# MoE overflow path: expert-bias seeding, gate rows and output accumulation, with the first overflow block split into an up half and a down half under two conditionals

A Trainium2 kernel in Tile, reviewed for correctness before it was run.

## The reference

~~~python
import math
import jax, jax.numpy as jnp
from jax import lax
import numpy as np
D_MODEL = 1024
BATCH = 1
SEQ = 256
DEPTH = 1
CHUNK = 64
Q_BLOCK = 128
ATT_WIDTH = D_MODEL // 2
ATT_HEAD_DIM = 64
ATT_HEADS = ATT_WIDTH // (2 * ATT_HEAD_DIM)
LRU_WIDTH = D_MODEL - ATT_WIDTH
LRU_BLOCKS = 8
LRU_BLOCK_DIM = LRU_WIDTH // LRU_BLOCKS
LRU_C = 8.0
CONV_WIDTH = 4
IN_COLS = 3 * ATT_WIDTH + 2 * LRU_WIDTH
N_EXPERTS = 32
TOP_K = 4
D_EXPERT = D_MODEL
SWIGLU_LIMIT = 7.0
SWIGLU_ALPHA = 1.702
EXPERT_BLOCK = 256
ALPHA = (2.0 * DEPTH) ** 0.25
BETA = (8.0 * DEPTH) ** -0.25
LN_EPS = 1e-5
SUBLN_EPS = 1e-5
kernel_name = "hybrid_diffattn_rglru_moe_deepnorm"
def layer_norm(x, g, b):
    xf = x.astype(jnp.float32)
    mu = jnp.mean(xf, axis=-1, keepdims=True)
    var = jnp.mean(jnp.square(xf - mu), axis=-1, keepdims=True)
    y = (xf - mu) * lax.rsqrt(var + LN_EPS) * g.astype(jnp.float32) + b.astype(jnp.float32)
    return y.astype(x.dtype)
def alibi_slopes(n):
    return jnp.asarray([2.0 ** (-8.0 * (i + 1) / n) for i in range(n)], dtype=jnp.float32)
def diff_attention(q, k, v, lam, subln_g, lam_init):
    B, S = q.shape[0], q.shape[1]
    nb = S // Q_BLOCK
    f32 = jnp.float32
    qf = (q.astype(f32) * (ATT_HEAD_DIM ** -0.5)).reshape(
        B, nb, Q_BLOCK, ATT_HEADS, 2, ATT_HEAD_DIM).transpose(1, 0, 3, 4, 2, 5)
    kf = k.astype(f32).transpose(0, 2, 3, 1, 4)
    vf = v.astype(f32).transpose(0, 2, 1, 3)
    slopes = alibi_slopes(ATT_HEADS)
    kpos = jnp.arange(S)
    def block(args):
        qb, bi = args
        qpos = bi * Q_BLOCK + jnp.arange(Q_BLOCK)
        s = jnp.einsum('bhmqd,bhmkd->bhmqk', qb, kf)
        dist = jnp.abs(qpos[:, None] - kpos[None, :]).astype(f32)
        bias = -slopes[:, None, None] * dist
        allowed = (kpos[None, :] // CHUNK) <= (qpos[:, None] // CHUNK)
        s = jnp.where(allowed, s + bias[None, :, None], -jnp.inf)
        p = jax.nn.softmax(s, axis=-1)
        a = p[:, :, 0] - lam * p[:, :, 1]
        return jnp.einsum('bhqk,bhkd->bhqd', a, vf)
    o = lax.map(block, (qf, jnp.arange(nb)))
    o = o.transpose(1, 0, 3, 2, 4).reshape(B, S, ATT_HEADS, 2 * ATT_HEAD_DIM)
    o = o * lax.rsqrt(jnp.mean(jnp.square(o), axis=-1, keepdims=True) + SUBLN_EPS)
    o = o * subln_g.astype(f32) * (1.0 - lam_init)
    return o.reshape(B, S, ATT_WIDTH)
def rg_lru_branch(xb, gb, conv_w, conv_b, w_a, b_a, w_x, b_x, lru_lambda):
    B, S = xb.shape[0], xb.shape[1]
    f32 = jnp.float32
    xc = lax.conv_general_dilated(
        xb, conv_w.astype(xb.dtype)[:, None, :], window_strides=(1,),
        padding=[(CONV_WIDTH - 1, 0)], dimension_numbers=('NWC', 'WIO', 'NWC'),
        feature_group_count=LRU_WIDTH)
    xc = xc.astype(f32) + conv_b.astype(f32)
    xh = xc.reshape(B, S, LRU_BLOCKS, LRU_BLOCK_DIM)
    r = jax.nn.sigmoid(jnp.einsum('bsnc,ncd->bsnd', xh, w_a.astype(f32)) + b_a.astype(f32)).reshape(B, S, LRU_WIDTH)
    i = jax.nn.sigmoid(jnp.einsum('bsnc,ncd->bsnd', xh, w_x.astype(f32)) + b_x.astype(f32)).reshape(B, S, LRU_WIDTH)
    log_a = -LRU_C * r * jax.nn.softplus(-lru_lambda.astype(f32))
    a = jnp.exp(log_a)
    u = jnp.sqrt(-jnp.expm1(2.0 * log_a)) * (i * xc)
    def combine(left, right):
        a1, b1 = left
        a2, b2 = right
        return a1 * a2, a2 * b1 + b2
    _, h = lax.associative_scan(combine, (a, u), axis=1)
    return (h * jax.nn.gelu(gb.astype(f32))).astype(xb.dtype)
def clamped_swiglu(h):
    x_glu = jnp.minimum(h[..., ::2], SWIGLU_LIMIT)
    x_lin = jnp.clip(h[..., 1::2], -SWIGLU_LIMIT, SWIGLU_LIMIT)
    return x_glu * jax.nn.sigmoid(SWIGLU_ALPHA * x_glu) * (x_lin + 1.0)
def moe(x, w_router, b_router, w_gu, b_gu, w_down, b_down):
    B, S, D = x.shape
    T = B * S
    A = T * TOP_K
    xt = x.reshape(T, D)
    logits = (xt @ w_router).astype(jnp.float32) + b_router.astype(jnp.float32)
    top_v, top_e = lax.top_k(logits, TOP_K)
    gates = jax.nn.softmax(top_v, axis=-1)
    flat_e = top_e.reshape(A)
    flat_tok = jnp.repeat(jnp.arange(T, dtype=jnp.int32), TOP_K)
    flat_g = gates.reshape(A)
    order = jnp.argsort(flat_e)
    sorted_e = flat_e[order]
    counts = jnp.bincount(flat_e, length=N_EXPERTS)
    starts = jnp.cumsum(counts) - counts
    padded = (counts + EXPERT_BLOCK - 1) // EXPERT_BLOCK * EXPERT_BLOCK
    pends = jnp.cumsum(padded)
    pstarts = pends - padded
    dest = pstarts[sorted_e] + (jnp.arange(A) - starts[sorted_e])
    num_blocks = (A + N_EXPERTS * (EXPERT_BLOCK - 1) + EXPERT_BLOCK - 1) // EXPERT_BLOCK
    R = num_blocks * EXPERT_BLOCK
    row_tok = jnp.zeros((R,), jnp.int32).at[dest].set(flat_tok[order])
    row_gate = jnp.zeros((R,), jnp.float32).at[dest].set(flat_g[order])
    block_e = jnp.minimum(
        jnp.searchsorted(pends, jnp.arange(num_blocks) * EXPERT_BLOCK, side='right'), N_EXPERTS - 1)
    def expert_block(args):
        tok, g, e = args
        xb = xt[tok]
        h = xb @ w_gu[e] + b_gu[e]
        y = clamped_swiglu(h) @ w_down[e] + b_down[e]
        return y * g[:, None].astype(y.dtype)
    ys = lax.map(expert_block, (row_tok.reshape(num_blocks, EXPERT_BLOCK),
                                row_gate.reshape(num_blocks, EXPERT_BLOCK), block_e))
    out = jax.ops.segment_sum(ys.reshape(R, D), row_tok, num_segments=T)
    return out.reshape(B, S, D).astype(x.dtype)
def setup_inputs(seed: int = 0) -> dict:
    key = jax.random.key(seed)
    ks = jax.random.split(key, 32)
    f32 = jnp.float32
    L = DEPTH
    nrm = lambda k, s, sc: jax.random.normal(k, s, f32) * sc
    x = jax.random.normal(ks[0], (BATCH, SEQ, D_MODEL), f32)
    ln0_g = 1.0 + nrm(ks[1], (D_MODEL,), 0.02)
    ln0_b = nrm(ks[2], (D_MODEL,), 0.02)
    w_in = nrm(ks[3], (L, D_MODEL, IN_COLS), D_MODEL ** -0.5)
    col_scale = jnp.ones((IN_COLS,), f32).at[2 * ATT_WIDTH:3 * ATT_WIDTH].set(BETA)
    w_in = w_in * col_scale
    conv_w = nrm(ks[4], (L, CONV_WIDTH, LRU_WIDTH), CONV_WIDTH ** -0.5)
    conv_b = nrm(ks[5], (L, LRU_WIDTH), 0.01)
    w_rg_a = nrm(ks[6], (L, LRU_BLOCKS, LRU_BLOCK_DIM, LRU_BLOCK_DIM), LRU_BLOCK_DIM ** -0.5)
    b_rg_a = nrm(ks[7], (L, LRU_BLOCKS, LRU_BLOCK_DIM), 0.01)
    w_rg_x = nrm(ks[8], (L, LRU_BLOCKS, LRU_BLOCK_DIM, LRU_BLOCK_DIM), LRU_BLOCK_DIM ** -0.5)
    b_rg_x = nrm(ks[9], (L, LRU_BLOCKS, LRU_BLOCK_DIM), 0.01)
    u = jax.random.uniform(ks[10], (L, LRU_WIDTH), f32, 0.9, 0.999)
    s = u ** (1.0 / LRU_C)
    lru_lambda = jnp.log(s) - jnp.log1p(-s)
    lam_q1 = nrm(ks[11], (L, ATT_HEAD_DIM), 0.1)
    lam_k1 = nrm(ks[12], (L, ATT_HEAD_DIM), 0.1)
    lam_q2 = nrm(ks[13], (L, ATT_HEAD_DIM), 0.1)
    lam_k2 = nrm(ks[14], (L, ATT_HEAD_DIM), 0.1)
    subln_g = 1.0 + nrm(ks[15], (L, 2 * ATT_HEAD_DIM), 0.02)
    w_out = nrm(ks[16], (L, D_MODEL, D_MODEL), BETA * D_MODEL ** -0.5)
    ln1_g = 1.0 + nrm(ks[17], (L, D_MODEL), 0.02)
    ln1_b = nrm(ks[18], (L, D_MODEL), 0.02)
    w_router = nrm(ks[19], (L, D_MODEL, N_EXPERTS), D_MODEL ** -0.5)
    b_router = nrm(ks[20], (L, N_EXPERTS), 0.01)
    w_gu = nrm(ks[21], (L, N_EXPERTS, D_MODEL, 2 * D_EXPERT), BETA * D_MODEL ** -0.5)
    b_gu = nrm(ks[22], (L, N_EXPERTS, 2 * D_EXPERT), 0.01)
    w_down = nrm(ks[23], (L, N_EXPERTS, D_EXPERT, D_MODEL), BETA * D_EXPERT ** -0.5)
    b_down = nrm(ks[24], (L, N_EXPERTS, D_MODEL), 0.01)
    ln2_g = 1.0 + nrm(ks[25], (L, D_MODEL), 0.02)
    ln2_b = nrm(ks[26], (L, D_MODEL), 0.02)
    return {"x": x, "ln0_g": ln0_g, "ln0_b": ln0_b, "w_in": w_in,
            "conv_w": conv_w, "conv_b": conv_b, "w_rg_a": w_rg_a, "b_rg_a": b_rg_a,
            "w_rg_x": w_rg_x, "b_rg_x": b_rg_x, "lru_lambda": lru_lambda,
            "lam_q1": lam_q1, "lam_k1": lam_k1, "lam_q2": lam_q2, "lam_k2": lam_k2,
            "subln_g": subln_g, "w_out": w_out, "ln1_g": ln1_g, "ln1_b": ln1_b,
            "w_router": w_router, "b_router": b_router, "w_gu": w_gu, "b_gu": b_gu,
            "w_down": w_down, "b_down": b_down, "ln2_g": ln2_g, "ln2_b": ln2_b}
def reference(x, ln0_g, ln0_b, w_in, conv_w, conv_b, w_rg_a, b_rg_a, w_rg_x, b_rg_x,
              lru_lambda, lam_q1, lam_k1, lam_q2, lam_k2, subln_g, w_out, ln1_g, ln1_b,
              w_router, b_router, w_gu, b_gu, w_down, b_down, ln2_g, ln2_b):
    B, S, _ = x.shape
    f32 = jnp.float32
    x = layer_norm(x, ln0_g, ln0_b)
    for l in range(DEPTH):
        lam_init = 0.8 - 0.6 * math.exp(-0.3 * l)
        proj = x @ w_in[l]
        q, k, v, xl, gl = jnp.split(
            proj, [ATT_WIDTH, 2 * ATT_WIDTH, 3 * ATT_WIDTH, 3 * ATT_WIDTH + LRU_WIDTH], axis=-1)
        q = q.reshape(B, S, ATT_HEADS, 2, ATT_HEAD_DIM)
        k = k.reshape(B, S, ATT_HEADS, 2, ATT_HEAD_DIM)
        v = v.reshape(B, S, ATT_HEADS, 2 * ATT_HEAD_DIM)
        lam = (jnp.exp(jnp.sum(lam_q1[l].astype(f32) * lam_k1[l].astype(f32)))
               - jnp.exp(jnp.sum(lam_q2[l].astype(f32) * lam_k2[l].astype(f32))) + lam_init)
        att = diff_attention(q, k, v, lam, subln_g[l], lam_init).astype(x.dtype)
        rec = rg_lru_branch(xl, gl, conv_w[l], conv_b[l], w_rg_a[l], b_rg_a[l],
                            w_rg_x[l], b_rg_x[l], lru_lambda[l])
        mixed = jnp.concatenate([att, rec], axis=-1) @ w_out[l]
        x = layer_norm(ALPHA * x + mixed, ln1_g[l], ln1_b[l])
        ffn = moe(x, w_router[l], b_router[l], w_gu[l], b_gu[l], w_down[l], b_down[l])
        x = layer_norm(ALPHA * x + ffn, ln2_g[l], ln2_b[l])
    return x
_drawn_inputs = setup_inputs
def setup_inputs(seed=0):
    import zlib
    import numpy as np
    out = dict(_drawn_inputs(seed))
    spreads = {}
    factors = {'conv_b': 4.69,
     'b_rg_a': 200.0,
     'b_rg_x': 200.0,
     'lam_k1': 3.06,
     'lam_q2': 2.98,
     'lam_k2': 3.97,
     'subln_g': 6.578,
     'b_router': 15.41,
     'b_gu': 26.181,
     'b_down': 8.0,
     'ln2_g': 21.995,
     'ln2_b': 22.011}
    for name, (base, spread) in spreads.items():
        noise = np.random.default_rng([zlib.crc32(name.encode()), seed]).standard_normal(out[name].shape)
        drawn = base * np.exp(spread * noise) if base else spread * noise
        out[name] = __import__('jax').numpy.asarray(drawn.astype(out[name].dtype))
    for name, factor in factors.items():
        out[name] = (out[name] * factor).astype(out[name].dtype)
    return out
~~~

## The kernel before

This version passed the check below.

Parts that the change does not touch are left out, as marked.

~~~python
import math
from contextlib import ExitStack
import concourse.bass as bass
import concourse.tile as tile
from concourse import mybir
from concourse._compat import with_exitstack
from concourse.masks import make_identity
F32 = mybir.dt.float32
F32R = mybir.dt.float32r
I32 = mybir.dt.int32
AF = mybir.ActivationFunctionType
OP = mybir.AluOpType
AX = mybir.AxisListType
ENG = mybir.EngineType
P = 128
D = 1024
T = 256
NT = T // P
KT = D // P
H = 4
NE = 32
CAP = 64
OCAP = 32
ALPHA = 2.0 ** 0.25
EPS = 1e-5
LAM_INIT = 0.8 - 0.6 * math.exp(-0.0)
BIG = 1e30
BIGGEST = 3.4028234663852886e38
NW1 = 6
LATE = 13
NPRE = 4
SLOTS = (0, 0, 0, 0, 2, 1, 0, 4, 0, 5)
NH = 6
NU = 4
NOF = (T - CAP) // OCAP
FIN = (10, 12)
WARM = 9
SB = 4
LOP = ((0, 2, 3), (1, 3), (1, 3), (0, 1, 3), (0, 1, 2, 3), (0, 2), (1,))
RING = 1024
TKW = dict(schedule_with_timeline_sim=True)
GROUPS = [[e, e + 1] for e in range(0, NE, 2)]
@with_exitstack
def trunk(ctx, tc, x, ln0_g, ln0_b, w_in, conv_w, conv_b, w_rg_a, b_rg_a, w_rg_x, b_rg_x,
# ... lines 45 to 48 left out
    V, A, PE, G, SP = nc.vector, nc.scalar, nc.tensor, nc.gpsimd, nc.sync
    PSUM = bass.MemoryType.PSUM
    keep = ctx.enter_context(tc.tile_pool(name="keep", bufs=1))
    wpool = ctx.enter_context(tc.tile_pool(name="wpool", bufs=NW1, reuse_waits="tile"))
    sb, sa, sr = ExitStack(), ExitStack(), ExitStack()
    pb = sb.enter_context(tc.tile_pool(name="pb", bufs=1, side="right"))
    pr = sr.enter_context(tc.tile_pool(name="pr", bufs=1, side="right"))
    pa = sa.enter_context(tc.tile_pool(name="pa", bufs=1))
    s1p, s2p = ExitStack(), ExitStack()
    psp = s1p.enter_context(tc.tile_pool(name="psp", bufs=4, space=PSUM, side="right"))
    pss = s2p.enter_context(tc.tile_pool(name="pss", bufs=2, space=PSUM))
# ... lines 60 to 62 left out
    def ps1(name):
        return psp.tile([P, 512], F32, tag="ps", name=name)
    def ps2(name):
        return pss.tile([P, 2, 512], F32, tag="sc", name=name)
    acc = [keep.tile([P, D], F32, name=f"acc{t}") for t in range(NT)]
    def kunit(t, name, shape=(P, D)):
        return keep.tile(list(shape), F32, tag=f"K{t}", name=name)
    def unit(tag, name, shape=(P, 4, T), dtype=F32):
        return pa.tile(list(shape), dtype, tag=tag, name=name)
    def wtile(name, pool=0):
        return (wpool, *wpool2)[pool].tile([P, 4096], F32, tag=f"w{pool}", name=name)
# ... lines 74 to 97 left out
    tmps = [pa.tile([P, 2, T], F32, tag="s", bufs=SB, name=f"xn{k2}") for k2 in range(SB)]
# ... lines 99 to 105 left out
    distm = pa.tile([P, 384], F32, name="distm")
    lamt = pa.tile([1, 6, 64], F32, tag="s", bufs=SB, name="lamt")
    lamr, lam2 = lamt[:, 0:4], lamt[:, 4:6]
    rows_d = pa.tile([16, P], F32, tag="rows", name="rows_d")
    rows_c = pa.tile([32, P], F32, tag="rows", name="rows_c")
    rows_1 = keep.tile([16, P], F32, name="rows_1")
    row_s = pa.tile([1, P], F32, name="row_s")
# ... lines 113 to 140 left out
    wr = pb.tile([P, KT, NE], F32, name="wr")
    SP.dma_start(wr.rearrange("p (d j) e -> p d (j e)", j=2), w_router[0].rearrange("(d p j) e -> p d (j e)", p=P, j=2))
    br = pb.tile([1, NE], F32, name="br")
    SP.dma_start(br, b_router)
    bgu = pa.tile([P, 2, 512], F32, tag="atto", name="bgu")
    bgs = [keep.tile([P, 512], F32R, name=f"bgu{i}") for i in range(2)]
# ... lines 147 to 152 left out
    W = {}
# ... lines 154 to 176 left out
    ident = keep.tile([P, P], F32, name="ident")
    make_identity(nc, ident)
    warm = keep.tile([P, 1], F32, name="warm")
    eps_t = keep.tile([P, 1], F32, name="eps_t")
    V.memset(eps_t, EPS)
    zero_t = keep.tile([P, 1], F32, name="zero_t")
    V.memset(zero_t, 0.0)
    A.activation(warm, eps_t, AF.Sqrt)
    ones = keep.tile([P, P], F32, name="ones")
# ... lines 186 to 190 left out
    before = pb.tile([P, P], F32, name="before")
# ... lines 192 to 194 left out
    iota2 = keep.tile([P, 2, CAP], F32, name="iota2")
# ... lines 196 to 198 left out
    def ln_var(st, name, pool):
        mv = pool.tile([P, 2], F32, tag="mv", bufs=2, name=f"mv_{name}")
        V.bn_aggr(mv, st)
        rs = pool.tile([P, 1], F32, tag="rs", bufs=2, name=f"rs_{name}")
        sq[name] = A.activation(rs, mv[:, 1:2], AF.Sqrt, bias=eps_t, scale=1.0)
        return mv, rs
    def ln_finish(st, name, pool):
        mv, rs = ln_var(st, name, pool)
        V.reciprocal(rs, rs)
        return mv, rs
    def split(hi, src, lo, eng=None, act=True):
        if act:
            A.activation(hi, src, AF.Copy)
# ... lines 212 to 221 left out
    def pieces(name):
        return [pr.tile([P, 1024], F32R, tag=tag, bufs=n, name=f"{tag}{name}") for tag, n in (("hi", 4), ("lo", 3))]
# ... lines 224 to 239 left out
    def split_out(c):
        for j in range(4):
            if (c, j) == (1, 3):
                hi = pr.tile([P, 1024], F32R, tag="hi", bufs=4, name="hio1_3")
                lo = keep.tile([P, D], F32R, tag="K1", name="loo1_3")
# ... lines 245 to 249 left out
    wps = [lps[1][:, i] for i in range(2)]
    def busy(n, ps=None):
        for i in range(n):
            PE.matmul(wps[0][:, :P] if ps is None else ps, ident, ident, start=True, stop=True)
    busy(WARM)
    gb = pa.tile([P, 2, KT], F32, name="gb")
    hold = pr.tile([P, 1024], F32R, tag="hi", bufs=4, name="hold")
    V.memset(f32(hold[:, 0:1]), 0.0)
    xh = pr.tile([P, KT, T], F32R, tag="xh", name="xh")
    pst = [psp.tile([P, 2, T], F32, tag="ps", name=f"xT{k2}") for k2 in range(4)]
    st0 = [pa.tile([P, 2, 6], F32, tag="st", bufs=2, name=f"st0_{t}") for t in range(NT)]
# ... lines 261 to 327 left out
    def pj(c):
        return [psp.tile([P, 2, T], F32, tag="ps", name=f"pj{c}_{h}") for h in range(2)]
# ... lines 330 to 347 left out
    lams = pa.tile([1, 2], F32, name="lams")
    lam1 = pa.tile([1, 1], F32, name="lam1")
    lam = pa.tile([P, 1], F32, name="lam")
# ... lines 351 to 364 left out
    def scores(h):
# ... lines 366 to 371 left out
        s = pa.tile([P, 2, 384], F32, tag="s", bufs=SB, name=f"s{h}")
# ... lines 373 to 375 left out
        mx = pa.tile([P, 2, 2], F32, tag="mx", bufs=2, name=f"mx{h}")
        zs = pa.tile([P, 2, 2], F32, tag="zs", bufs=2, name=f"zs{h}")
# ... lines 378 to 396 left out
    pc = pa.tile([P, 8, 4], F32, name="pc")
# ... lines 398 to 410 left out
    csp = pa.tile([P, 4], F32, name="csp")
    e1 = pa.tile([P, 4], F32, name="e1")
    s1 = pa.tile([P, 4], F32, name="s1")
    z1 = pa.tile([P, 4], F32, name="z1")
    h1 = pa.tile([P, 4], F32, name="h1")
    ncsp = pa.tile([P, 4], F32, name="ncsp")
# ... lines 417 to 426 left out
    G.tensor_mul(h1, h1, s1)
    G.tensor_scalar(h1, h1, 2.0, None, op0=OP.mult)
    G.tensor_scalar(csp, pc[:, 7], -1.0, 0.0, op0=OP.mult, op1=OP.max)
    G.tensor_add(csp, csp, h1)
    G.tensor_scalar(ncsp, csp, 8.0, None, op0=OP.mult)
    G.tensor_scalar(csp, csp, -8.0, None, op0=OP.mult)
    v_sb = unit("U2", "v_sb", (P, NT, 512))
    vps = [ps1(f"v{t}") for t in range(NT)]
    def values(ks):
        for k in ks:
            hi, lo = halves[2, k // 2]
            for t in range(NT):
                ts = slice(t * P, (t + 1) * P)
                for i, (a, b) in enumerate(((xh[:, k, ts], hi[:, k % 2]), (xo[:, k, ts], hi[:, k % 2]),
                                            (xh[:, k, ts], lo[:, k % 2]))):
                    PE.matmul(vps[t], a, b, start=k == 0 and i == 0, stop=k == KT - 1 and i == 2)
    def weights_t(h):
        ps = ps1(f"aT{h}")
# ... lines 445 to 456 left out
    for which, dst, bi in ((0, r_t, 5), (1, i_t, 6)):
        for h in range(2):
            ps = psp.tile([P, 2, T], F32, tag="ps", name=f"gate{which}_{h}")
            for m in range(2):
                PE.matmul(ps[:, m], wg[:, which, 2 * h + m], xc[:, 2 * h + m], start=True, stop=True)
            for m in range(2):
                b = 2 * h + m
                with tc.issue_after(sm["exp"].ins):
                    sig = A.activation(dst[:, b], ps[:, m], AF.Sigmoid, bias=pc[:, bi, b:b + 1])
        values((6 + which,))
# ... lines 467 to 471 left out
    V.tensor_mul(i_t, i_t, xc)
    with tc.issue_after(sig.ins):
        for b in range(4):
            A.activation(th[:, b], r_t[:, b], AF.Tanh, scale=ncsp[:, b:b + 1])
# ... lines 476 to 478 left out
    V.scalar_tensor_tensor(th, a2, 1.0, th, op0=OP.add, op1=OP.mult)
    with tc.issue_after(v_out.ins):
        for b in range(2):
            V.tensor_copy(bgs[b], bgu[:, b])
            V.tensor_sub(bgs[b][64:128, :], bgu[64:128, b], f32(bgs[b][64:128, :]))
    two = keep.tile([P, 64], F32, name="two")
    G.tensor_add(two, ident[:, 0:64], ident[:, 64:128])
    gps = pj(4)
    proj(4, gps, range(0, 2))
    gsub = pa.tile([P, 1], F32, name="gsub")
    gb1 = keep.tile([P, 2, KT], F32, name="gb1")
    ps = ps1("gb1_ps")
    small_transpose(gsub, row_s, ps, 1)
    V.tensor_scalar(gsub, gsub, 1.0 - LAM_INIT, None, op0=OP.mult)
    ps = ps1("gb1_ps")
    for j in range(2):
# ... lines 495 to 499 left out
    ms = pa.tile([P, NT, H], F32, name="ms")
    op = [ps2(f"op{qt}")[:, 0].rearrange("p (h c) -> p h c", h=H) for qt in range(NT)]
    for qt in range(NT):
        for h in range(H):
            for kt in range(qt + 1):
                PE.matmul(op[qt][:, h], sm[h][:, 1, (qt + kt) * P:(qt + kt + 1) * P], v_sb[:, kt, h * P:(h + 1) * P],
                          start=kt == 0, stop=kt == qt, skip_group_check=True)
    with tc.issue_after(aexp.ins):
        for qt in range(NT):
            for h in range(H):
# ... lines 510 to 512 left out
    for qt in range(NT):
        for h in range(H):
            V.tensor_scalar(on[:, qt, h], op[qt][:, h], ms[:, qt, h:h + 1], None, op0=OP.mult)
    with tc.issue_after(msq.ins):
        A.activation(th, th, AF.Sqrt)
    proj(4, gps, range(2, 6))
    wrg = pb.tile([P, KT, NE], F32, name="wrg")
    wrb = pb.tile([P, KT, NE], F32, name="wrb")
    wsum = pb.tile([P, 2, NE], F32, name="wsum")
    cwb = pb.tile([P, 2, NE], F32, name="cwb")
    G.tensor_mul(wrg, wr, gb1[:, 0, :, None].to_broadcast([P, KT, NE]))
    G.tensor_mul(wrb, wr, gb1[:, 1, :, None].to_broadcast([P, KT, NE]))
    V.tensor_reduce(wsum[:, 0], wrg.rearrange("p k e -> p e k"), axis=AX.X, op=OP.add)
    V.tensor_reduce(wsum[:, 1], wrb.rearrange("p k e -> p e k"), axis=AX.X, op=OP.add)
    atth = pa.tile([P, 4, T], F32R, tag="atth", name="atth")
    atto = pa.tile([P, 4, T], F32R, tag="atto", name="atto")
    for hh in range(2):
        atp = ps2(f"atp{hh}")[:, 0].rearrange("p (h t) -> p h t", h=2)
        for h in range(2):
            for qt in range(NT):
                PE.transpose(atp[:, h, qt * P:(qt + 1) * P], on[:, qt, 2 * hh + h], ident)
        hs = slice(2 * hh, 2 * hh + 2)
        A.activation(atth[:, hs], atp, AF.Identity, bias=zero_t, scale=gsub)
        att_lo = V.scalar_tensor_tensor(atto[:, hs], atp, gsub, f32(atth[:, hs]), op0=OP.mult, op1=OP.subtract)
    with tc.issue_after(att_lo.ins):
        V.tensor_mul(th, th, i_t)
    rec = unit("U4", "rec")
# ... lines 540 to 546 left out
    reco = unit("B", "reco", dtype=F32R)
    with tc.issue_after(msq.ins):
        for h in range(2):
            hs = slice(2 * h, 2 * h + 2)
            A.activation(gl[:, hs], gps[h], AF.Gelu_apprx_tanh)
            V.tensor_mul(rec[:, hs], rec[:, hs], gl[:, hs])
            split(rech[:, hs], rec[:, hs], reco[:, hs])
    split_out(1)
    ps = ps2("cw_ps")[:, 0]
    PE.matmul(ps[:, :2 * NE], ones, wsum, start=True, stop=False, skip_group_check=True)
    PE.matmul(ps[:, NE:2 * NE], ones[0:1, :], br, start=False, stop=True, skip_group_check=True)
    V.tensor_copy(cwb, ps[:, :2 * NE].rearrange("p (a b) -> p a b", a=2))
    mix = [[ps1(f"mix{t}_{n}") for n in range(2)] for t in range(NT)]
    def out_mm(t, n, h, o, hl, first, last):
        ts, ns = slice(t * P, (t + 1) * P), slice(n * 512, (n + 1) * 512)
        for i, (a, b) in enumerate(((h[:, ts], hl[0][:, ns]), (o[:, ts], hl[0][:, ns]), (h[:, ts], hl[1][:, ns]))):
            PE.matmul(mix[t][n], a, b, start=first and i == 0, stop=last and i == 2)
    for j in range(4):
        for t in range(NT):
            for n in range(2):
                out_mm(t, n, atth[:, j], atto[:, j], halves[5, j], j == 0, False)
    def out_rec(t, n, js=range(4)):
        for j in js:
            out_mm(t, n, rech[:, j], reco[:, j], halves[6, j], False, j == 3)
    pgu, begun, picks = [], {}, {}
    sgu, smc = ExitStack(), ExitStack()
    def open_pgu():
        pgu.append(sgu.enter_context(tc.tile_pool(name="pgu", bufs=3, space=PSUM, reuse_waits="tile")))
    def begin_gu(e, bs=range(2)):
        ps = begun.setdefault(e, {})
        if not ps:
            picks[e] = keep.tile([P, 2, CAP], F32R, tag="pick", bufs=2, name=f"pick{e}")
            A.activation(picks[e], two.rearrange("p (g c) -> p g c", g=2)[:, :, e:e + 1].to_broadcast([P, 2, CAP]),
                         AF.Copy)
        for b in bs:
            ps[b] = pgu[-1].tile([P, 512], F32, tag="gu", name=f"h{e}_{b}")
            PE.matmul(ps[b], picks[e].rearrange("p g w -> p (g w)"), bgs[b], start=True, stop=False,
                      skip_group_check=True)
    def begin_more(e):
        ps = mc(f"h{e}")
        for q in range(4):
            g, b = q // 2, q % 2
            pick = two[:, 32 * g + e:32 * g + e + 1].to_broadcast([P, OCAP])
            PE.matmul(ps[q * OCAP:(q + 1) * OCAP], pick, f32(bgs[b]), start=True, stop=False, skip_group_check=True)
        return {0: ps}
    zero_i = keep.tile([1, 1], I32, name="zero_i")
    V.memset(zero_i, 0)
    def hint(label, cond):
        tc.mark_branch_hint_location(label, cond, [ENG.PE])
    n1 = [kunit(t, f"n1_{t}") for t in range(NT)]
    rT = pr.tile([P, KT, T], F32, tag="xh", name="rT")
    sel = keep.tile([P, NT, NE], F32, name="sel")
    gate = keep.tile([P, NT, NE], F32, name="gate")
    posm = keep.tile([P, NT, NE], F32, name="posm")
    st1 = [pb.tile([P, 2, 6], F32, tag="st", bufs=2, name=f"st1_{t}") for t in range(NT)]
    def residual(t, n):
        ns = slice(n * 512, (n + 1) * 512)
        V.scalar_tensor_tensor(acc[t][:, ns], acc[t][:, ns], ALPHA, mix[t][n], op0=OP.mult, op1=OP.add)
        V.bn_stats(st1[t][:, n], acc[t][:, ns])
    def rows_t(t, n):
        ps = ps2(f"rT{t}_{n}")[:, 0] if t == 0 else ps1(f"rT{t}_{n}")
        for j in range(4):
            k = n * 4 + j
            PE.transpose(ps[:, j * P:(j + 1) * P], pairs(acc[t])[:, k // 2, k % 2], ident)
        return A.activation(rT[:, n * 4:n * 4 + 4, t * P:(t + 1) * P], ps.rearrange("p (j n) -> p j n", j=4), AF.Copy)
    def logits(t, ps, ks=range(KT)):
        for k in ks:
            PE.matmul(ps, rT[:, k, t * P:(t + 1) * P], wrg[:, k], start=k == 0, stop=k == KT - 1)
    def small(tag, t, n):
        return pb.tile([P, n], F32, tag=tag, bufs=2, name=f"{tag}{t}")
    L, rem = [], []
    def top4(t, ps, mv, rs):
        nm, lb = small("nm", t, 1), small("lb", t, NE)
        m, z = small("m8", t, 8), small("z", t, NE + 4)
        l, r = keep.tile([P, NE + 4], F32, name=f"L{t}"), keep.tile([P, 2], F32, name=f"rem{t}")
# ... lines 622 to 628 left out
        V.max(m, l[:, :NE])
        V.tensor_scalar(r[:, 0:1], m[:, 0:1], -1.0, None, op0=OP.mult)
        V.memset(m[:, 4:8], -BIGGEST)
        V.match_replace(z, m, l, -BIGGEST)
        return V.tensor_tensor(sel[:, t], z[:, :NE], l[:, :NE], op=OP.not_equal)
    def normal(t, mv, rs, nm=None):
        if nm is None:
            V.tensor_scalar(n1[t], acc[t], mv[:, 0:1], rs, op0=OP.subtract, op1=OP.mult)
        else:
            A.activation(n1[t], acc[t], AF.Identity, bias=nm, scale=rs)
        G.memset(acc[t], 0.0)
    out_rec(0, 0)
    residual(0, 0)
# ... lines 642 to 654 left out
    rows_t(1, 0)
    hint("over0", nc.values_load(zero_i, engines=[ENG.PE], min_val=0, max_val=1))
    s2p.close()
    open_pgu()
# ... lines 659 to 665 left out
    def hot_tile(es, n, tag):
        return keep.tile([P, NT, n], F32, tag=f"S{tag}", name=f"S{es[0]}")
    def hot_rows(S, t, width, pm, eng):
        for i in range(S.shape[-1] // width):
            last = eng.tensor_scalar(S[:, t, i * width:(i + 1) * width], iota2[:, 0, 0:width], pm[:, t, i:i + 1],
                                     None, op0=OP.is_equal)
        return last
    def gather(es, width, pm, eng, tag):
        S = hot_tile(es, len(es) * width, tag)
        for t in range(NT):
            hot_rows(S, t, width, pm, eng)
        return S, [], tag
    def gather_ps(S, ps, k, t, start):
        n = S.shape[-1]
        PE.matmul(ps[:, (k % 4) * n:(k % 4 + 1) * n], pairs(n1[t])[:, k // 2, k % 2], S[:, t],
                  start=start, stop=t == NT - 1, skip_group_check=True)
    def gather_out(S, xg, ps, k):
        n = S.shape[-1]
        o, s = xg[:, k % 4], ps[:, (k % 4) * n:(k % 4 + 1) * n]
        g, b = gb1[:, 0, k:k + 1], gb1[:, 1, k:k + 1]
        if k >= 4:
            V.tensor_scalar(o, s, g, b, op0=OP.mult, op1=OP.add)
        else:
            A.activation(o, s, AF.Identity, bias=b, scale=g)
    def gather_tile(S, tag, half):
        return wk.tile([P, 4, S.shape[-1]], F32, tag=f"xg{tag}", bufs=2 if tag == "o" else 3, name=f"xg{half}")
    def gather_mm(S, xg, tag, half):
        xg.append(gather_tile(S, tag, half))
        ps = mc("xg_ps")
        ks = range(half * 4, half * 4 + 4)
        for k in ks:
            for t in range(NT):
                gather_ps(S, ps, k, t, t == 0)
        for k in ks:
            gather_out(S, xg[half], ps, k)
    pos = [ps1(f"pos{t}")[:, :NE] for t in range(NT)]
    cps = ps1("cnt_ps")
    spx = ExitStack()
    px = spx.enter_context(tc.tile_pool(name="px", bufs=1, space=PSUM, reuse_waits="tile"))
    xps = [px.tile([P, 512], F32, name="xg_ps0")] + [ps1("xg_ps1")] * 3
    S0 = hot_tile(GROUPS[0], 2 * CAP, "g")
    def placed(t):
        V.scalar_tensor_tensor(posm[:, t], pos[t], 1.0, sel[:, t], op0=OP.add, op1=OP.mult)
        return hot_rows(S0, t, CAP, posm, V)
    PE.matmul(pos[0], before, sel[:, 0], start=True, stop=True)
    PE.matmul(pos[1], ones, sel[:, 0], start=True, stop=False)
    placed(0)
    busy(2, cps[:, P:2 * P])
    top4(1, lg[1], mv1, rs1)
    PE.matmul(pos[1], before, sel[:, 1], start=False, stop=True)
    for t in range(NT):
        PE.matmul(cps[0:1, :NE], ones[:, 0:1], sel[:, t], start=t == 0, stop=t == NT - 1)
# ... lines 718 to 720 left out
    cnt = keep.tile([1, NE], I32, name="cnt")
    with tc.issue_after(hot.ins):
        V.tensor_copy(cnt, cps[0:1, :NE])
    sr.close()
    sb.close()
    loop = ExitStack()
    wk = loop.enter_context(tc.tile_pool(name="wk", bufs=2, side="right", reuse_waits="tile"))
    xg0 = gather_tile(S0, "g", 0)
    for k in range(4):
        gather_ps(S0, xps[k], k, 1, False)
    for k in range(4):
        gather_out(S0, xg0, xps[k], k)
    spx.close()
    sa.close()
    for i in range(5):
        wpool2.append(ctx.enter_context(tc.tile_pool(name=f"wpool{i + 2}", bufs=1, reuse_waits="tile")))
        if i == 2:
            bd = wpool2[2].tile([P, 2 * D], F32, name="bd")
# ... lines 739 to 744 left out
    pdn = loop.enter_context(tc.tile_pool(name="pdn", bufs=1, space=PSUM, reuse_waits="tile", side="right"))
    pmc = [smc.enter_context(tc.tile_pool(name="pmc", bufs=3, space=PSUM, reuse_waits="tile", side="right"))]
    def mc(name):
        return pmc[-1].tile([P, 512], F32, tag="gu", name=name)
    def gu_mm(e, xg, o, w, mid=None):
        ng = P // w
        n = 2 * D // ng
        if w == CAP:
            begin_gu(e, [b for b in range(2) if b not in begun.get(e, {})])
        ps = begun.pop(e) if w == CAP else begin_more(e)
        nb = n // 512
        order = [(k, b) for k in range(KT - 2) for b in range(nb)]
        order += [(k, b) for b in range(nb) for k in range(KT - 2, KT)]
        for i, (k, b) in enumerate(order):
            if mid:
                mid(i)
            for g in range(ng):
                c0 = g * n + b * 512
                PE.matmul(ps[b][g * w:(g + 1) * w], xg[k // 4][:, k % 4, o:o + w],
                          W[e, k][:, c0:c0 + 512],
                          start=False, stop=k == KT - 1, skip_group_check=True)
        return ps
    def swiglu(e, ps, b, g):
        ns = slice(b * 256, (b + 1) * 256)
        l = wk.tile([P, 256], F32, tag="l", name=f"l{e}")
        s = wk.tile([P, 256], F32, tag="sg", name=f"sg{e}")
        V.tensor_scalar(g[:, ns], ps[b][:, 0::2], 7.0, None, op0=OP.min)
        A.activation(s, g[:, ns], AF.Sigmoid, scale=1.702)
        V.tensor_scalar(l, ps[b][:, 1::2], 7.0, -7.0, op0=OP.min, op1=OP.max)
        V.scalar_tensor_tensor(l, l, 1.0, g[:, ns], op0=OP.add, op1=OP.mult)
        V.tensor_mul(g[:, ns], l, s)
    def act_t(e, g, b, at):
        ps = mc(f"actT_ps{e}")
        gj = g[:, b * 256:(b + 1) * 256].rearrange("p (u j) -> p j u", j=2)
        for j in range(2):
            PE.transpose(ps[:, j * P:(j + 1) * P], gj[:, j], ident)
        A.activation(at, ps[:, :2 * P].rearrange("p (c n) -> p c n", c=2), AF.Copy)
    def gtile(e):
        return wk.tile([P, 512], F32, tag="g", bufs=1, name=f"g{e}")
    def down_mm(e, at, ps, c):
        b, g = c // 2, c % 2
        for j in range(2):
            for n in range(2):
                gs = slice((n + e) % 2 * CAP, (n + e) % 2 * CAP + CAP)
                PE.matmul(ps[n][gs], at[:, 2 * b + j, g * CAP:(g + 1) * CAP], w_dn(e, 2 * g + b, j, n * 512, 512),
                          start=c + j == 0, stop=c + j == 4, skip_group_check=True)
    def dtiles(e):
        return [pdn.tile([P, 512], F32, tag=f"dn{n}", name=f"y{e}_{n}") for n in range(2)]
    def ytile(e, n):
        return wk.tile([P, 512], F32, tag=f"y{n}", bufs=1, name=f"ysb{e}_{n}")
    def gate_rows(e):
        sg = wk.tile([P, NT, 3 * CAP], F32, tag="sgate", bufs=1, name=f"sgate{e}")
        for i in range(3):
            for t in range(NT):
                o = e + i % 2
                G.tensor_scalar(sg[:, t, i * CAP:(i + 1) * CAP], iota2[:, 0], posm[:, t, o:o + 1],
                                gate[:, t, o:o + 1], op0=OP.is_equal, op1=OP.mult)
        return sg
    def gate_t(e, sg):
        ps = mc(f"gt_ps{e}").rearrange("p (n t) -> p n t", n=2)
        for n in range(2):
            for t in range(NT):
                PE.transpose(ps[:, n, t * P:(t + 1) * P], sg[:, t, n * CAP:n * CAP + P], ident)
        gt = wk.tile([P, 2, T], F32, tag="gtT", bufs=1, name=f"gtT{e}")
        A.activation(gt, ps, AF.Copy)
        return gt
    def combine(t, n, y, gt, pp):
        PE.matmul(pp, gt[:, n, t * P:(t + 1) * P], y, start=True, stop=True)
        ns = slice(n * 512, (n + 1) * 512)
        V.tensor_add(acc[t][:, ns], acc[t][:, ns], pp)
    def shifted(e, i):
        pm = wk.tile([P, NT, 1], F32, tag="pm", name=f"pm{e}_{i}")
        V.tensor_scalar(pm, posm[:, :, e:e + 1], -float(CAP + i * OCAP), None, op0=OP.add)
        return pm
    def more(e, i):
        pm = shifted(e, i)
        xg = gather([e], OCAP, pm, V, "o")
        for half in range(2):
            gather_mm(*xg, half)
        g = gtile(e)
        ao = wk.tile([P, 2, P], F32, tag="l", name=f"actTo{e}")
        swiglu(e, gu_mm(e, xg[1], 0, OCAP), 0, g)
        act_t(e, g, 0, ao)
        ng, n = P // OCAP, 256
        sg = wk.tile([P, NT, P], F32, tag="sg", name=f"sgateo{e}")
        for t in range(NT):
            for g in range(ng):
                V.tensor_scalar(sg[:, t, g * OCAP:(g + 1) * OCAP], iota2[:, 0, 0:OCAP], pm[:, t, 0:1],
                                gate[:, t, e:e + 1], op0=OP.is_equal, op1=OP.mult)
        ps = mc(f"gto_ps{e}")
        for t in range(NT):
            PE.transpose(ps[:, t * P:(t + 1) * P], sg[:, t], ident)
        gt = wk.tile([P, T], F32, tag="sg", name=f"gtTo{e}")
        A.activation(gt, ps[:, :T], AF.Copy)
        ps = mc(f"yo{e}")
        for k in range(KT):
            for g in range(ng):
                m, j = k // 2, k % 2
                PE.matmul(ps[g * OCAP:(g + 1) * OCAP, :n], ao[:, j, m * OCAP:(m + 1) * OCAP],
                          w_dn(e, m, j, g * n, n), start=k == 0, stop=k == KT - 1, skip_group_check=True)
        y = wk.tile([P, n], F32, tag="l", name=f"yo{e}")
        A.activation(y, ps[:, :n], AF.Copy)
        for t in range(NT):
            for g in range(ng):
                gs, ns = slice(g * OCAP, (g + 1) * OCAP), slice(g * n, (g + 1) * n)
                pp = mc(f"cbo{e}_{t}_{g}")
                PE.matmul(pp[:, :n], gt[gs, t * P:(t + 1) * P], y[gs, :], start=True, stop=True)
                V.tensor_add(acc[t][:, ns], acc[t][:, ns], pp[:, :n])
    counts = {}
    def count(e):
        counts[e] = nc.values_load(cnt[0:1, e:e + 1], engines=[ENG.PE, ENG.DVE, ENG.Activation], min_val=0, max_val=T)
    def ready(e):
        count(e)
        hint(f"over{e}", counts[e] > CAP)
    def overflow(e):
        c = counts.pop(e)
        with tc.If(c > CAP, preferred_fallthrough_block=True, label=f"over{e}"):
            hint(f"more{e}_1", c > CAP + OCAP)
            if e == NE - 1:
                for t in range(NT):
                    V.memset(acc[t], 0.0)
            more(e, 0)
            with tc.If(c > CAP + OCAP, preferred_fallthrough_block=True, label=f"more{e}_1"):
                hint(f"more{e}_3", c > CAP + 3 * OCAP)
                more(e, 1)
                more(e, 2)
                with tc.If(c > CAP + 3 * OCAP, preferred_fallthrough_block=True, label=f"more{e}_3"):
                    for i in range(3, NOF):
                        more(e, i)
            if e == NE - 1:
                for t in range(NT):
                    fin(t, ident, acc[t])
    where = {e: (i, j) for i, g in enumerate(GROUPS) for j, e in enumerate(g)}
    xgs = {0: (S0, [xg0], "g")}
    def need(i, eng, half):
        if i < len(GROUPS):
            es = GROUPS[i]
            if i not in xgs:
                xgs[i] = gather(es, CAP, posm[:, :, es[0]:es[-1] + 1], eng, "g")
            gather_mm(*xgs[i], half)
    def start_acc(n):
        w = bd
        ns = slice(n * 512, (n + 1) * 512)
        gT = wk.tile([NE + 1, T], F32, tag="l", name=f"gT{n}")
        ps = mc(f"gT{n}")
        for t in range(NT):
            PE.transpose(ps[:NE, t * P:(t + 1) * P], gate[:, t], ident)
        V.memset(gT[NE:NE + 1], ALPHA)
        V.tensor_copy(gT[:NE], ps[:NE, :T])
        pg = mc(f"g1_{n}")
        PE.matmul(pg, ones[:1], w[:1, D + n * 512:D + (n + 1) * 512], start=True, stop=True)
        for t in range(NT):
            tmp = gtile(f"x{n}_{t}")
            ab = mc(f"ab{n}_{t}")
            V.scalar_tensor_tensor(tmp, n1[t][:, ns], ALPHA, pg, op0=OP.mult, op1=OP.mult)
            PE.matmul(ab, gT[:, t * P:(t + 1) * P], w[:NE + 1, ns], start=True, stop=True)
            V.tensor_add(tmp, tmp, ab)
            V.tensor_add(acc[t][:, ns], acc[t][:, ns], tmp)
    with tc.issue_after(evac.ins), tc.issue_after(sq["ln1_1"].ins), tc.issue_after(hot.ins):
        for t in range(NT):
            A.activation(L[t], L[t], AF.Exp, bias=rem[t][:, 0:1], scale=1.0)
            V.tensor_mul(L[t][:, :NE], L[t][:, :NE], sel[:, t])
            V.tensor_reduce(rem[t][:, 1:2], L[t][:, :NE], axis=AX.X, op=OP.add)
            V.reciprocal(rem[t][:, 1:2], rem[t][:, 1:2])
            V.tensor_scalar(gate[:, t], L[t][:, :NE], rem[t][:, 1:2], None, op0=OP.mult)
    def ahead(e, h):
        while nchunk[0] < min(len(seq), NH * e + h + len(SLOTS)):
            load_chunk()
    def first(e, mid=None):
        gi, gj = where[e]
        ps = gu_mm(e, xgs[gi][1], gj * CAP, CAP, mid)
        ahead(e, NU)
        g = gtile(e)
        for b in range(2):
            swiglu(e, ps, b, g)
        return g
    def finish(t):
        if pend:
            for n in range(2):
                combine(t, n, pend[0][n], pend[1], mc(f"cb{e}_{n}"))
    pend = None
    count(0)
    overflow(0)
    for e in range(NE - 1):
        if e > 0:
            overflow(e)
        g = first(e, lambda i: (i == 3 and ready(e + 1), e == 0 and i == 6 and need(0, V, 1)))
        finish(e % 2)
        if e % 2 == 0:
            sg = gate_rows(e)
        else:
            gt = gate_t(e, sg)
        at = wk.tile([P, 4, P], F32, tag="actT", bufs=1, name=f"actT{e}")
        for b in range(2):
            act_t(e, g, b, at[:, 2 * b:2 * b + 2])
            if e < NE - 2:
                begin_gu(e + 1, (b,))
        need(where[e][0] + 1, G, where[e][1])
        if e == LATE:
            for n in range(2):
                start_acc(n)
        if e % 2 == 0:
            ps = dtiles(e)
        if e < NE - 2:
            for j in range(4):
                down_mm(e, at, ps, j)
            ahead(e, NH)
        if e % 2:
            pend = [ytile(e, n) for n in range(2)], gt
            for n in range(2):
                A.activation(pend[0][n], ps[n], AF.Copy)
    smc.close()
    sgu.close()
    pgu.append(loop.enter_context(tc.tile_pool(name="pend", bufs=2, space=PSUM, reuse_waits="tile")))
    pmc.append(pgu[-1])
    pfin = loop.enter_context(tc.tile_pool(name="pfin", bufs=1, space=PSUM, reuse_waits="tile"))
    fps = [[pfin.tile([P, 512], F32, tag=f"fin{t}_{n}", name=f"fin{t}_{n}") for n in range(2)] for t in range(NT)]
    def fin(t, a, b, ns=range(2), start=False, stop=False):
        for n in ns:
            PE.matmul(fps[t][n], a if a is ident else a[:, n, t * P:(t + 1) * P],
                      b[n] if a is not ident else b[:, n * 512:(n + 1) * 512],
                      start=start, stop=stop, skip_group_check=True)
    todo = [lambda t=t, n=n: fin(t, ident, acc[t], (n,), True) for t in range(NT) for n in range(2)]
    todo += [lambda n=n: fin(1, pend[1], pend[0], (n,)) for n in range(2)]
    e = NE - 1
    g = first(e, lambda i: i in FIN and todo.pop(0)())
    down_mm(e - 1, at, ps, 0)
    todo.pop(0)()
    gt = gate_t(e, sg)
    at2 = wk.tile([P, 4, P], F32, tag="xgg", bufs=3, name=f"actT{e}")
    for b in range(2):
        act_t(e, g, b, at2[:, 2 * b:2 * b + 2])
    for j in range(1, 4):
        down_mm(e - 1, at, ps, j)
        if todo:
            todo.pop(0)()
    overflow(e)
    lnc = [kunit(i, n) for i, n in enumerate(("g2b", "b2b"))]
    for i, row in enumerate((ln2_g, ln2_b)):
        SP.dma_start(lnc[i], row.to_broadcast([P, D]))
    for j in range(4):
        down_mm(e, at2, ps, j)
    of = out.rearrange("b (t p) d -> p (b t) d", p=P)
    y = [ytile(e, n) for n in range(2)]
    st2 = [wk.tile([P, 2, 6], F32, tag="st2", name=f"st2_{t}") for t in range(NT)]
    def scaled_rows(t, n):
        ns = slice(n * 512, (n + 1) * 512)
        mv, rs = ln2[t]
        V.scalar_tensor_tensor(acc[t][:, ns], fps[t][n], mv[:, 0:1], lnc[0][:, ns], op0=OP.subtract, op1=OP.mult)
        V.scalar_tensor_tensor(acc[t][:, ns], acc[t][:, ns], rs, lnc[1][:, ns], op0=OP.mult, op1=OP.add)
    with tc.manual_schedule(engines={ENG.DVE, ENG.Activation}):
        A.activation(warm, eps_t, AF.Sqrt)
        A.activation(y[0], ps[0], AF.Copy)
        V.tensor_copy(y[1], ps[1])
        for t in range(NT):
            fin(t, gt, y, stop=True)
        ln2 = []
        for t in range(NT):
            for n in range(2):
                V.bn_stats(st2[t][:, n], fps[t][n])
                if (t, n) == (1, 0):
                    V.reciprocal(ln2[0][1], ln2[0][1])
            ln2.append(ln_var(st2[t], f"ln2_{t}", wk))
        ns = slice(512, 1024)
        mv, rs = ln2[1]
        nm = wk.tile([P, 1], F32, bufs=1, name="nm")
        a = acc[1][:, ns]
        V.scalar_tensor_tensor(acc[0][:, :512], fps[0][0], ln2[0][0][:, 0:1], lnc[0][:, :512],
                               op0=OP.subtract, op1=OP.mult)
        V.reciprocal(rs, rs)
# ... lines 1015 to 1017 left out
        G.tensor_add(a, a, lnc[1][:, ns])
        V.scalar_tensor_tensor(acc[0][:, :512], acc[0][:, :512], ln2[0][1], lnc[1][:, :512], op0=OP.mult, op1=OP.add)
        scaled_rows(0, 1)
        scaled_rows(1, 0)
    for t, n in ((0, 0), (0, 1), (1, 0), (1, 1)):
        ns = slice(n * 512, (n + 1) * 512)
        SP.dma_start(of[:, t, ns], acc[t][:, ns])
    loop.close()
_INS = ['x', 'ln0_g', 'ln0_b', 'w_in', 'conv_w', 'conv_b', 'w_rg_a', 'b_rg_a', 'w_rg_x', 'b_rg_x',
        'lru_lambda', 'lam_q1', 'lam_k1', 'lam_q2', 'lam_k2', 'subln_g', 'w_out', 'ln1_g', 'ln1_b',
        'w_router', 'b_router', 'w_gu', 'b_gu', 'w_down', 'b_down', 'ln2_g', 'ln2_b']
_OUTS = [((1, 256, 1024), 'float32')]
def kernel(**inputs):
# ... lines 1031 to 1034 left out
    from concourse.bass_utils import run_bass_kernel_spmd as _run
    nc = _bacc.Bacc("TRN2", target_bir_lowering=False, num_devices=1, dynamic_dma_scratch_size=RING)
    arrays, args = {}, []
    for name in _INS:
        a = _np.ascontiguousarray(inputs[name])
        arrays[f"in_{name}_dram"] = a
        args.append(nc.dram_tensor(f"in_{name}_dram", a.shape, _mybir.dt.from_np(a.dtype), kind="ExternalInput").ap())
    for i, (shape, dtype) in enumerate(_OUTS):
        dt = _mybir.dt.from_np(_np.dtype(dtype))
        args.append(nc.dram_tensor(f"out_{i}_dram", shape, dt, kind="ExternalOutput").ap())
    with _tile.TileContext(nc, **TKW) as tc:
        trunk(tc, *args)
    r = _run(nc, [arrays], core_ids=[0])
    return r.results[0]["out_0_dram"]
~~~

## The change

The change makes the path for experts with more than `CAP` tokens cheaper and lets part of it overlap the main expert work. Bias seeding becomes two full-width float32r matmuls from a masked selector, gate rows are computed once and replicated, and the final adds cover 512 columns instead of 256. The first overflow block is split: `more_up` runs before the expert's main gate/up matmuls, and `more_down` runs after them in its own `If`. The intermediate activation and transposed gates are held in dedicated `go` and `gto` tiles in between.

~~~diff
--- before.py
+++ after.py
@@ -583,12 +583,14 @@
             PE.matmul(ps[b], picks[e].rearrange("p g w -> p (g w)"), bgs[b], start=True, stop=False,
                       skip_group_check=True)
     def begin_more(e):
         ps = mc(f"h{e}")
-        for q in range(4):
-            g, b = q // 2, q % 2
-            pick = two[:, 32 * g + e:32 * g + e + 1].to_broadcast([P, OCAP])
-            PE.matmul(ps[q * OCAP:(q + 1) * OCAP], pick, f32(bgs[b]), start=True, stop=False, skip_group_check=True)
+        pick = wk.tile([P, 2, P], F32R, tag="l", name=f"picko{e}")
+        V.memset(f32(pick), 0.0)
+        for b in range(2):
+            V.tensor_copy(pick[:, b].rearrange("p (g b c) -> p b g c", g=2, b=2)[:, b], picks[e][:, :, :OCAP])
+        for b in range(2):
+            PE.matmul(ps, pick[:, b], bgs[b], start=b == 0, stop=False, skip_group_check=True)
         return {0: ps}
     zero_i = keep.tile([1, 1], I32, name="zero_i")
     V.memset(zero_i, 0)
     def hint(label, cond):
@@ -815,28 +817,32 @@
     def shifted(e, i):
         pm = wk.tile([P, NT, 1], F32, tag="pm", name=f"pm{e}_{i}")
         V.tensor_scalar(pm, posm[:, :, e:e + 1], -float(CAP + i * OCAP), None, op0=OP.add)
         return pm
-    def more(e, i):
+    def more_up(e, i):
         pm = shifted(e, i)
         xg = gather([e], OCAP, pm, V, "o")
+        sg = wk.tile([P, NT, P], F32, tag="sg", name=f"sgateo{e}")
         for half in range(2):
             gather_mm(*xg, half)
-        g = gtile(e)
-        ao = wk.tile([P, 2, P], F32, tag="l", name=f"actTo{e}")
-        swiglu(e, gu_mm(e, xg[1], 0, OCAP), 0, g)
-        act_t(e, g, 0, ao)
-        ng, n = P // OCAP, 256
-        sg = wk.tile([P, NT, P], F32, tag="sg", name=f"sgateo{e}")
+        h = gu_mm(e, xg[1], 0, OCAP)
         for t in range(NT):
-            for g in range(ng):
-                V.tensor_scalar(sg[:, t, g * OCAP:(g + 1) * OCAP], iota2[:, 0, 0:OCAP], pm[:, t, 0:1],
-                                gate[:, t, e:e + 1], op0=OP.is_equal, op1=OP.mult)
+            V.tensor_scalar(sg[:, t, :OCAP], iota2[:, 0, 0:OCAP], pm[:, t, 0:1], gate[:, t, e:e + 1],
+                            op0=OP.is_equal, op1=OP.mult)
+            V.tensor_copy(sg[:, t, OCAP:].rearrange("p (g c) -> p g c", c=OCAP),
+                          sg[:, t, None, :OCAP].to_broadcast([P, P // OCAP - 1, OCAP]))
         ps = mc(f"gto_ps{e}")
         for t in range(NT):
             PE.transpose(ps[:, t * P:(t + 1) * P], sg[:, t], ident)
-        gt = wk.tile([P, T], F32, tag="sg", name=f"gtTo{e}")
+        gt = wk.tile([P, T], F32, tag="gto", bufs=1, name=f"gtTo{e}")
         A.activation(gt, ps[:, :T], AF.Copy)
+        g = wk.tile([P, 256], F32, tag="go", bufs=1, name=f"go{e}")
+        swiglu(e, h, 0, g)
+        return g, gt
+    def more_down(e, g, gt):
+        ng, n = P // OCAP, 256
+        ao = wk.tile([P, 2, P], F32, tag="l", name=f"actTo{e}")
+        act_t(e, g, 0, ao)
         ps = mc(f"yo{e}")
         for k in range(KT):
             for g in range(ng):
                 m, j = k // 2, k % 2
@@ -844,37 +850,49 @@
                           w_dn(e, m, j, g * n, n), start=k == 0, stop=k == KT - 1, skip_group_check=True)
         y = wk.tile([P, n], F32, tag="l", name=f"yo{e}")
         A.activation(y, ps[:, :n], AF.Copy)
         for t in range(NT):
-            for g in range(ng):
-                gs, ns = slice(g * OCAP, (g + 1) * OCAP), slice(g * n, (g + 1) * n)
-                pp = mc(f"cbo{e}_{t}_{g}")
-                PE.matmul(pp[:, :n], gt[gs, t * P:(t + 1) * P], y[gs, :], start=True, stop=True)
-                V.tensor_add(acc[t][:, ns], acc[t][:, ns], pp[:, :n])
+            for h in range(ng // 2):
+                pp = mc(f"cbo{e}_{t}_{h}")
+                for i in range(2):
+                    gs = slice((2 * h + i) * OCAP, (2 * h + i + 1) * OCAP)
+                    PE.matmul(pp[:, i * n:(i + 1) * n], gt[gs, t * P:(t + 1) * P], y[gs, :], start=True, stop=True,
+                              skip_group_check=True)
+                ns = slice(h * 512, (h + 1) * 512)
+                V.tensor_add(acc[t][:, ns], acc[t][:, ns], pp)
+    def more(e, i):
+        more_down(e, *more_up(e, i))
     counts = {}
     def count(e):
         counts[e] = nc.values_load(cnt[0:1, e:e + 1], engines=[ENG.PE, ENG.DVE, ENG.Activation], min_val=0, max_val=T)
     def ready(e):
         count(e)
         hint(f"over{e}", counts[e] > CAP)
     def overflow(e):
-        c = counts.pop(e)
+        c = counts[e]
+        last = e == NE - 1
         with tc.If(c > CAP, preferred_fallthrough_block=True, label=f"over{e}"):
             hint(f"more{e}_1", c > CAP + OCAP)
-            if e == NE - 1:
+            if last:
                 for t in range(NT):
                     V.memset(acc[t], 0.0)
-            more(e, 0)
             with tc.If(c > CAP + OCAP, preferred_fallthrough_block=True, label=f"more{e}_1"):
                 hint(f"more{e}_3", c > CAP + 3 * OCAP)
                 more(e, 1)
                 more(e, 2)
                 with tc.If(c > CAP + 3 * OCAP, preferred_fallthrough_block=True, label=f"more{e}_3"):
                     for i in range(3, NOF):
                         more(e, i)
-            if e == NE - 1:
+            if last:
+                more(e, 0)
                 for t in range(NT):
                     fin(t, ident, acc[t])
+            else:
+                held[e] = more_up(e, 0)
+    held = {}
+    def overflow_down(e):
+        with tc.If(counts[e] > CAP, preferred_fallthrough_block=True, label=f"down{e}"):
+            more_down(e, *held.pop(e))
     where = {e: (i, j) for i, g in enumerate(GROUPS) for j, e in enumerate(g)}
     xgs = {0: (S0, [xg0], "g")}
     def need(i, eng, half):
         if i < len(GROUPS):
@@ -927,14 +945,16 @@
     overflow(0)
     for e in range(NE - 1):
         if e > 0:
             overflow(e)
-        g = first(e, lambda i: (i == 3 and ready(e + 1), e == 0 and i == 6 and need(0, V, 1)))
+        g = first(e, lambda i: (i == 3 and hint(f"down{e}", counts[e] > CAP), e == 0 and i == 6 and need(0, V, 1)))
         finish(e % 2)
         if e % 2 == 0:
             sg = gate_rows(e)
         else:
             gt = gate_t(e, sg)
+        overflow_down(e)
+        ready(e + 1)
         at = wk.tile([P, 4, P], F32, tag="actT", bufs=1, name=f"actT{e}")
         for b in range(2):
             act_t(e, g, b, at[:, 2 * b:2 * b + 2])
             if e < NE - 2:
~~~

## The check

The check is the build for the chip, then a run in the instruction-level simulator with its race detector on. The run must end, and the outputs must be finite and agree with the reference within bounds. The ways it can end:

A. it passes
B. a data race: two accesses to the same memory (SBUF, PSUM or DRAM) that nothing orders, a PSUM bank conflict among them
C. a semaphore race: a wait that different increments can meet, or an increment or clear that is not ordered with a wait and can change what the wait sees
D. deadlock or hang: instructions wait on each other for ever, whether the build finds the cycle, the simulator stops, or the run times out
E. NaN or inf turns up in an output or on the way
F. wrong values: finite, but they differ from the reference by more than the check allows
G. a read of memory that was never written or still holds another tile's data, or an access out of bounds
H. the build refuses the kernel: no space, an operand or instruction that the hardware rules do not allow, or a check of the builder such as low-precision accumulation
I. the chip stops the program with an error

## The review, before the run

**Bias selector, `begin_more`.** `picks[e][:, g]` holds column `32*g+e` of `two`. The rearranged copy fills columns `(2g+b)*32` to `+31` of `pick[:, b]`, and the memset covers the rest. Row block q = 2g+b therefore receives `bgs[b]` row 32g+e, high and low parts together, as in the old four matmuls. `start=b == 0` writes all 128 partitions by 512 columns. The second bias matmul and `gu_mm` then accumulate on set bits.

`picks[e]` must exist at `overflow(e)`. For e = 1..30 it is made in iteration e-1. For e = 31 it is made inside `first(31)`, before `overflow(31)`. For e = 0 it depends on an elided call after the early `open_pgu()`, which has no other evident purpose there. With two slots, `picks[e+2]` is written only after every read of `picks[e]`.

**float32r typing.** This place deserves the least trust. `V.memset(f32(pick), 0.0)` writes float32 into a tile that a float32r matmul consumes, and `tensor_copy` reads `picks[e]` as float32r. Visible older code reads float32r on VectorE through `f32(...)`, and its matmul operands have float32r producers. The values 0 and 1 are exact, so only a builder rule about producers or input dtype could object.

**Held tiles.** `go` and `gto` have one slot each. The nested `more(e, 1..)` calls finish before `held[e] = more_up(e, 0)`, so nothing overwrites the held pair before `overflow_down(e)`. The next writer is `overflow(e+1)`. The main path's `g` uses another tag. Both conditionals test the same `counts[e] > CAP`, so the down half never reads unwritten tiles. A tile first written in one `If` and read in a later one is new here, but trace order and slot release support it.

**Weights.** For e up to 29, `more_down(e)` reads chunks 6e+4 and 6e+5. `ahead(e, NU)` loads at most up to chunk 6e+13, which replaces 6e+3. The down chunks are replaced only by `ahead(e, NH)`, after `overflow_down`.

**PSUM slots.** `more_up` uses two `xg_ps`, then `h`, then `gto_ps`. With three slots this is easy. For e = 31 there are two: `h` and `gto_ps` fit once the gather banks are drained. The down half needs one bank at a time.

**SBUF.** The addition is 2 KiB per partition. Visible loop-phase tiles come to about 26 KB in `keep`, 25 KB in `wk` and 172 KB of weights and `bd`. That is near 224,000 of 228,352 bytes if only the 1 KiB ring is reserved. It is tight but should fit. `pick` is 256 words, the same as the existing `l` tag.

**Combined output bank.** Two K=32 matmuls from different row groups now write the two halves of one `pp`. Both use `start=True`. The second clears bits but not data, and nothing accumulates later, so the values are right; `gather_ps` already packs groups this way. The Trainium skill's PSUM page warns that different row tiles writing one bank and quadrant at once can collide on silicon. Both writers are on one in-order queue, so an engine-level race detector should see them as ordered, but a stricter model could report a bank conflict.

**Gate rows.** Columns 0:32 are computed and the other 96 copied from them. Ranges are disjoint, the whole `[P, 128]` is initialised, and both ops are on VectorE under Tile's tracking.

**Control.** The `down{e}` hint comes after `counts[e]` is loaded. `ready(e+1)` still precedes `overflow(e+1)`, including 31. Both blocks use only PE, DVE and Activation, the engines that hold the count. Keeping counts in the dictionary adds no runtime live range past the down `If`.

**Last expert.** The accumulators are cleared, nested blocks run, then `more(e, 0)` and `fin`. The order of sums changes harmlessly.

Chances: A 60%, B 7%, C 1%, D 4%, E 1%, F 4%, G 3%, H 19%, I 1%.

Forecast: A.

## The result

The version failed with a data race.

~~~text
PsumBankConflict: PSUM bank conflict (core 0): PE WRITE(cbo25_0_0_28189) and the earlier PE WRITE(cbo25_0_0_28189) both use PSUM bank 4, partitions 0-31, and nothing orders them: the earlier instruction is PE instruction #2471 and engine PE is only synchronized with PE instructions through #2470. PSUM collision: two Tensor Engine matmuls from different row tiles (stationary operands at SBUF partitions 0 and 32, tiling mode 32x128) write the same PSUM bank quadrant (partitions 0-127 and 0-127) without ordering. The PE array runs different row tiles of one tiling mode concurrently; on trn2 this is NRT error 1004 (PSUM_COLLISION) at 4 or more fp32 columns per matmul and silently wrong sums at 1-2 columns. Order the two with a semaphore wait, or put them on different banks. (neuron-cc's scheduler fences such pairs, in a pass concourse does not run; Tile serializes the accesses to each PSUM bank.)
Prior Instruction I-28190 :  PE Matmult wait:S[Activation_49]>=1581 out=[dt.float32@cbo25_0_0_28189_set:[[512, 128], [1, 256]]] in=[dt.float32@yo25_28187_set:[[256, 32], [1, 256]], dt.float32@gtTo25_28065_set:[[256, 32], [1, 128]]] start_tensor_calc=True stop_tensor_calc=True tile_size=(32, 128) tile_position=(0, 0) 
Current Instruction I-28191 :  PE Matmult out=[dt.float32@cbo25_0_0_28189_set+256:[[512, 128], [1, 256]]] in=[dt.float32@yo25_28187_set+8192:[[256, 32], [1, 256]], dt.float32@gtTo25_28065_set+8192:[[256, 32], [1, 128]]] start_tensor_calc=True stop_tensor_calc=True tile_size=(32, 128) tile_position=(32, 0)  update:S[PE_49]+=2
~~~

## The repair

A later version passed the same check. Against the failing version:

~~~diff
--- before.py
+++ after.py
@@ -844,27 +844,25 @@
         act_t(e, g, 0, ao)
         ps = mc(f"yo{e}")
         for k in range(KT):
             for g in range(ng):
                 m, j = k // 2, k % 2
                 PE.matmul(ps[g * OCAP:(g + 1) * OCAP, :n], ao[:, j, m * OCAP:(m + 1) * OCAP],
                           w_dn(e, m, j, g * n, n), start=k == 0, stop=k == KT - 1, skip_group_check=True)
         y = wk.tile([P, n], F32, tag="l", name=f"yo{e}")
         A.activation(y, ps[:, :n], AF.Copy)
-        for t in range(NT):
-            for h in range(ng // 2):
-                pp = mc(f"cbo{e}_{t}_{h}")
-                for i in range(2):
-                    gs = slice((2 * h + i) * OCAP, (2 * h + i + 1) * OCAP)
-                    PE.matmul(pp[:, i * n:(i + 1) * n], gt[gs, t * P:(t + 1) * P], y[gs, :], start=True, stop=True,
-                              skip_group_check=True)
-                ns = slice(h * 512, (h + 1) * 512)
-                V.tensor_add(acc[t][:, ns], acc[t][:, ns], pp)
+        for g in range(ng):
+            gs, ns = slice(g * OCAP, (g + 1) * OCAP), slice(g * n, (g + 1) * n)
+            pp = mc(f"cbo{e}_{g}").rearrange("p (t n) -> p t n", t=NT)
+            for t in range(NT):
+                PE.matmul(pp[:, t], gt[gs, t * P:(t + 1) * P], y[gs, :], start=True, stop=True, skip_group_check=True)
+            for t in range(NT):
+                V.tensor_add(acc[t][:, ns], acc[t][:, ns], pp[:, t])
     def more(e, i):
         more_down(e, *more_up(e, i))
     counts = {}
     def count(e):
         counts[e] = nc.values_load(cnt[0:1, e:e + 1], engines=[ENG.PE, ENG.DVE, ENG.Activation], min_val=0, max_val=T)
     def ready(e):
         count(e)
         hint(f"over{e}", counts[e] > CAP)
     def overflow(e):
~~~

## Why

The fault is in the matmuls that feed the final adds of `more_down`. The new loop takes one PSUM bank per pair of row groups, `pp = mc(f"cbo{e}_{t}_{h}")`, and fills it with two matmuls that nothing separates. With `gs = slice((2 * h + i) * OCAP, (2 * h + i + 1) * OCAP)` and `OCAP = 32`, the pair for h = 0 contracts over partitions 0–31 and then 32–63. The pair for h = 1 uses 64–95 and then 96–127. Both matmuls of a pair write all 128 output partitions of one bank, one into columns 0–255 and the other into 256–511.

The stationary operand `gt[gs, t * P:(t + 1) * P]` has 32 partitions, so each matmul occupies one 32-row strip of the array. The tool prints exactly this: `tile_size=(32, 128)` for both, `tile_position=(0, 0)` for the first and `tile_position=(32, 0)` for the second. The output offset +256 is the second half of the bank. The input offset +8192 is 32 rows of 256 words. The tile name cbo25_0_0 gives e = 25, t = 0, h = 0, so the two instructions are i = 0 and i = 1 of that first pair.

Different row tiles run at the same time in the array, as the Trainium skill's page "TensorE: Matmul & The Clock Gate" describes. Issue order on the PE queue therefore does not keep the two writes apart. The printed first matmul carries no semaphore update and the second carries no wait. That matches the message that PE is synchronized with PE instructions only through #2470, while the earlier writer is #2471. The disjoint columns do not help, because the conflict is counted by bank and quadrant.

The version before gave every row group its own tile, `pp = mc(f"cbo{e}_{t}_{g}")`, and read each with its own `V.tensor_add`. Two row groups could meet in a bank only when a slot was used again, and then the add stood between them.

The repair turns the packing round. It loops `for g in range(ng):` on the outside, takes `pp = mc(f"cbo{e}_{g}")` once per row group, and lets t choose the half: `PE.matmul(pp[:, t], gt[gs, t * P:(t + 1) * P], y[gs, :], ...)`. Both matmuls in a bank now use the same `gs`, hence the same row tile. The next row group takes another tile, and a slot comes round again only after the two adds that read it. This removes the concurrent writers, so it is a cure and not a silenced check. The price is eight adds of 256 columns in place of four of 512, the same number of adds as the version before.

In that hunk the rearrange only names the two halves, and the split `V.tensor_add` follows from the new layout. `skip_group_check=True` stays in the repair, so the flag alone does not bring the report. The printed repair touches nothing else. The new selector in `begin_more`, the copied gate rows, the held tiles and the two conditionals all remain in the version that passed.

By the code all four pairs of every `more_down` have the same form. The evidence does not settle why expert 25 is the first reported, nor why no wait was emitted here although the message says that Tile serializes the accesses to each bank. Keeping the packing and adding a wait between the two matmuls, which the tool offers as an alternative, is not run.

## On a chip

Yes, by the tool message and by the Trainium skill's page "PSUM — Partial Sum Buffer": two writes from different row tiles of one tiling mode into one bank and quadrant raise PSUM_COLLISION, error 1004, at 4 or more fp32 columns, and each of these writes 256. This kernel was not run on a chip.

## The review in hindsight

The review found the exact place and the exact rule, then let it go with 7% on B and a forecast of A. The sentence "`gather_ps` already packs groups this way" was cited for the values, and for those it holds, but it says nothing about the collision. There the stationary operand is `pairs(n1[t])[:, k // 2, k % 2]`, all 128 partitions, so every matmul in that bank uses the full array. Here it is `gt[gs, ...]` with 32 partitions, and `gs` differs between the two writers of one `pp`. Comparing the partition slices would have shown that the precedent does not cover row tiles.

The wrong step is "Both writers are on one in-order queue, so an engine-level race detector should see them as ordered". That was assumed of the checker. The same sentence allows that a stricter model could report a bank conflict, and that reserve got too little weight, since row tiles can overlap in time although they are issued in order.

The older loop, with one `mc` tile per `t` and `g`, kept the row groups in separate tiles, and the change gave that up. "Least trust" went to the float32r selector, which stayed unchanged in the version that passed.

## What to carry to other kernels

When several matmuls are packed into one PSUM bank, compare the start partition and height of their stationary operands as well as their output columns. Row slices at 0, 32, 64 and 96 are different row tiles that can run at once, and disjoint columns or one shared queue do not separate them. Check that outputs of one tiling mode packed into one bank and quadrant share a row tile, that a bank and quadrant passing from one row tile of that mode to another has a wait or an explicit drain between the two writers, and that no `start=True` clears the bits of a group still accumulating in the same bank and quadrant. Before citing an existing packed bank as precedent, check that it contracts over the same partitions throughout.
